# A change to a kernel

A Trainium2 kernel in raw Bass. Each change is traced through the code before it is run; then its result is given, and at the end why.

## The inputs

From the reference program:

~~~python
D_MODEL = 1024
BATCH = 1
SEQ = 128
DEPTH = 2
DEC_BATCH = 1
DEC_SEQ = 512
PAST_LEN = 128
GRID_W = 64
D_CONV = 512
CONV_WIDTH = 31
N_HEADS = 4
HEAD_DIM = 64
V_DIM = 2 * HEAD_DIM
D_QK = N_HEADS * 2 * HEAD_DIM
D_ATTN = N_HEADS * V_DIM
D_MIX = D_CONV + D_ATTN
D_IN = 2 * D_CONV + 2 * D_QK + D_ATTN
N_EXPERTS = 16
EC_FACTOR = 2
D_EXPERT = 1024
ROPE_BASE = 10000.0
ROPE_AXIS = HEAD_DIM // 2
EPS = 1e-6
Q_BLOCK = 128
kernel_name = "hymba_conformer_diffattn_ec_dit_step"
_drawn_inputs = setup_inputs
def setup_inputs(seed: int = 0) -> dict:
    key = jax.random.key(seed)
    ks = jax.random.split(key, 32)
    def nrm(k, shape, scale):
        return jax.random.normal(k, shape, jnp.float32) * scale
    gain = lambda k, shape: 1.0 + nrm(k, shape, 0.01)
    return {
        "x_prompt": nrm(ks[0], (BATCH, SEQ, D_MODEL), 1.0),
        "x_sample": nrm(ks[1], (DEC_BATCH, DEC_SEQ, D_MODEL), 1.0),
        "c": nrm(ks[2], (DEC_BATCH, D_MODEL), 1.0),
        "cache_k": nrm(ks[3], (DEC_BATCH, DEPTH, PAST_LEN, N_HEADS, 2, HEAD_DIM), 1.0),
        "cache_v": nrm(ks[4], (DEC_BATCH, DEPTH, PAST_LEN, N_HEADS, V_DIM), 1.0),
        "c_ctx": nrm(ks[5], (D_MODEL,), 1.0),
        "norm1_g": gain(ks[6], (DEPTH, D_MODEL)),
        "w_mod": nrm(ks[7], (DEPTH, D_MODEL, 6 * D_MODEL), 0.5 * D_MODEL ** -0.5),
        "b_mod": nrm(ks[8], (DEPTH, 6 * D_MODEL), 0.02),
        "w_in": nrm(ks[9], (DEPTH, D_MODEL, D_IN), D_MODEL ** -0.5),
        "conv_w": nrm(ks[10], (DEPTH, CONV_WIDTH, D_CONV), CONV_WIDTH ** -0.5),
        "conv_b": nrm(ks[11], (DEPTH, D_CONV), 0.02),
        "conv_ln_g": gain(ks[12], (DEPTH, D_CONV)),
        "conv_ln_b": nrm(ks[13], (DEPTH, D_CONV), 0.02),
        "lambda_q1": nrm(ks[14], (DEPTH, HEAD_DIM), 0.1),
        "lambda_k1": nrm(ks[15], (DEPTH, HEAD_DIM), 0.1),
        "lambda_q2": nrm(ks[16], (DEPTH, HEAD_DIM), 0.1),
        "lambda_k2": nrm(ks[17], (DEPTH, HEAD_DIM), 0.1),
        "subln_g": gain(ks[18], (DEPTH, V_DIM)),
        "w_out": nrm(ks[19], (DEPTH, D_MIX, D_MODEL), D_MIX ** -0.5),
        "norm2_g": gain(ks[20], (DEPTH, D_MODEL)),
        "w_router": nrm(ks[21], (DEPTH, D_MODEL, N_EXPERTS), D_MODEL ** -0.5),
        "w_gate": nrm(ks[22], (DEPTH, N_EXPERTS, D_MODEL, D_EXPERT), D_MODEL ** -0.5),
        "w_up": nrm(ks[23], (DEPTH, N_EXPERTS, D_MODEL, D_EXPERT), D_MODEL ** -0.5),
        "w_down": nrm(ks[24], (DEPTH, N_EXPERTS, D_EXPERT, D_MODEL), D_EXPERT ** -0.5),
        "final_norm_g": gain(ks[25], (D_MODEL,)),
    }
def setup_inputs(seed=0):
    import zlib
    import numpy as np
    out = dict(_drawn_inputs(seed))
    spreads = {}
    factors = {'norm1_g': 5.74,
     'conv_b': 6.766,
     'conv_ln_g': 8.0,
     'conv_ln_b': 8.0,
     'lambda_k2': 2.717,
     'subln_g': 8.0,
     'norm2_g': 6.4,
     'final_norm_g': 5.554}
    for name, (base, spread) in spreads.items():
        noise = np.random.default_rng([zlib.crc32(name.encode()), seed]).standard_normal(out[name].shape)
        drawn = base * np.exp(spread * noise) if base else spread * noise
        out[name] = __import__('jax').numpy.asarray(drawn.astype(out[name].dtype))
    for name, factor in factors.items():
        out[name] = (out[name] * factor).astype(out[name].dtype)
    return out
~~~

## The kernel

This version passes the check below. Parts that the changes do not touch are left out, as marked.

~~~python
import math
from contextlib import ExitStack
import numpy as np
import concourse.bass as bass
from concourse import mybir
D = 1024
DEPTH = 2
N_CTX, N_LAT, PAST = 128, 512, 128
N_TOK = N_CTX + N_LAT
H, HD = 4, 64
VD = 2 * HD
D_CONV, TAPS = 512, 31
GRID_W = 64
ROPE_BASE, ROPE_AXIS = 10000.0, HD // 2
EXPERTS, D_EXP = 16, 1024
CAP_CTX, CAP_LAT = 2 * N_CTX // EXPERTS, 2 * N_LAT // EXPERTS
CAP = CAP_LAT + CAP_CTX
EPS = 1e-6
P = 128
KD = D // P
TILES = N_TOK // P
# ... lines 22 to 26 left out
BANK = 512
UNIT = KD * BANK
SLOTS = 6
# ... lines 30 to 41 left out
UNIT_SLOTS = ((2, 3, 4, 5, 1, 0), (1, 0, 4, 5, 3, 2))
OUT_SLOTS = ((1, 0), (3, 2))
MOD_LIST = ([(0, m) for m in MOD_ORDER] + [(1, m) for m in MOD_ORDER[:MOD_FIRST]],
            [(1, m) for m in MOD_ORDER[MOD_FIRST:]])
MOD_EARLY = (MOD_FIRST, 0)
MOD_BLOCK = 8
ATT = TILES * H
OUT_TILES = (1, 2, 3, 4, 0)
C_BMOD, C_N1, C_N2, C_CB, C_LG, C_LB, C_SUB, C_ALL = 0, 48, 56, 64, 68, 72, 76, 77
class Signal:
    def __init__(self, sem, per_layer, unit=1):
        self.sem, self.per_layer, self.unit = sem, per_layer, unit
    def at(self, layer, n):
        return self.sem, (n + layer * self.per_layer) * self.unit
def build(nc, x_prompt, x_sample, c, cache_k, cache_v, c_ctx, norm1_g, w_mod, b_mod, w_in, conv_w, conv_b,
          conv_ln_g, conv_ln_b, lambda_q1, lambda_k1, lambda_q2, lambda_k2, subln_g, w_out, norm2_g,
          w_router, w_gate, w_up, w_down, final_norm_g, rope_cos, rope_sin,
          y_prompt, y_sample, new_cache_k, new_cache_v):
    f32, u32 = mybir.dt.float32, mybir.dt.uint32
    ALU, ACT = mybir.AluOpType, mybir.ActivationFunctionType
    AX = mybir.AxisListType.X
    lam_init = [0.8 - 0.6 * math.exp(-0.3 * l) for l in range(DEPTH)]
    ctx = ExitStack()
    with ctx:
        def sb(name, shape, dt=f32):
            return ctx.enter_context(nc.sbuf_tensor(name, shape, dt))
        def signal(name, per_layer=0, unit=1):
            return Signal(ctx.enter_context(nc.semaphore(name)), per_layer, unit)
        x_res = nc.dram_tensor("x_res", (N_TOK, D), f32, kind="Internal").ap()
        x_unit = nc.dram_tensor("x_unit", (N_TOK, D), f32, kind="Internal").ap()
        ring = sb("weight_ring", [P, SLOTS, UNIT])
        free_slots = ring[:, SLOTS - 2:SLOTS, :].rearrange("p s n -> p (s n)")
        mix = sb("mix", [P, KD, N_TOK])
        u_gate = sb("u_gate", [P, CH * U_LEN])
        u = u_gate[:, :].rearrange("p (c n) -> p c n", c=CH)
        gate1 = u_gate[:, 0:2 * D].rearrange("p (v n) -> p v n", v=2)
# ... lines 78 to 85 stand in the diff
        picked_t = v_sb[:, D:D + KD * CAP].rearrange("p (k n) -> p k n", k=KD)
# ... lines 87 to 95 stand in the diff
        acc = free_slots[:, 0:CH * C_LEN].rearrange("p (c n) -> p c n", c=CH)
        o = CH * C_LEN
        rope_tmp = free_slots[:, o:o + H * N_LAT].rearrange("p (b n) -> p b n", b=H)
        prob = free_slots[:, o:o + 4 * N_TOK].rearrange("p (b c n) -> p b c n", b=2, c=2)
        a_row = free_slots[:, o + 4 * N_TOK:o + 6 * N_TOK].rearrange("p (b n) -> p b n", b=2)
        a_col = free_slots[:, o + 6 * N_TOK:o + 7 * N_TOK]
        conv_rstd = rope_tmp[:, 0:2, :].rearrange("p b n -> p (b n)")[:, 0:C_LEN]
        gate1_cols = free_slots[:, 0:2 * D].rearrange("p (v k n) -> p v k n", v=2, k=KD)
# ... lines 104 to 109 stand in the diff
        past_k_t = sb("past_k_t", [P, DEPTH, H, PAST])
        past_v = sb("past_v", [P, DEPTH, H * VD])
        gate2 = sb("gate2", [CAP, D])
        scale2_x = sb("scale2_x", [P, KD, CAP])
        shift2_x = sb("shift2_x", [P, KD, CAP])
        ident = sb("ident", [P, P])
        ones = sb("ones", [P, P])
        conv_cols = sb("conv_cols", [P, DEPTH, TAPS * CH])
        par_cols = sb("par_cols", [P, DEPTH, C_ALL])
        cond_rows = free_slots[0:2 * KD, 0:P]
        conv_rows = free_slots[0:TAPS * CH, P:P + DEPTH * P].rearrange("p (l n) -> p l n", l=DEPTH)
        par_rows = free_slots[0:C_ALL, 3 * P:3 * P + DEPTH * P].rearrange("p (l n) -> p l n", l=DEPTH)
        past_k = x_norm[:, 0:DEPTH * BANK].rearrange("p (l n) -> p l n", l=DEPTH)
        o_tok_flat = o_tok[:, :, :, :].rearrange("p b h n -> p (b h n)")
        lam_rows = o_tok_flat[:, 0:DEPTH * 4 * HD].rearrange("p (l f n) -> p l f n", l=DEPTH, f=4)
        lam_prod = o_tok_flat[:, DEPTH * 4 * HD:DEPTH * 6 * HD].rearrange("p (l f n) -> p l f n", l=DEPTH, f=2)
        cond_silu = sb("cond_silu", [P, KD, STRIP])
        mod_rows = x_tile[:, 0, 0:BANK]
        pair_sum = sb("pair_sum", [P, 2])
        lam_e = sb("lam_e", [P, DEPTH, 2])
        neg_lam = sb("neg_lam", [P, DEPTH])
        sub_cols = sb("sub_cols", [P, DEPTH])
        router = sb("router", [P, DEPTH, KD, EXPERTS])
        mod = sb("mod", [P, DEPTH, 6 * KD, 2])
        scale1 = sb("scale1", [P, DEPTH, KD, 2])
        scale2 = sb("scale2", [P, KD, 2])
        ssq = sb("ssq", [P, TILES + 1])
        mean_sq = sb("mean_sq", [P, TILES + 1])
        rstd = sb("rstd", [P, TILES + 1])
        neg_half = sb("neg_half", [P, TILES])
        eps = sb("eps", [P, 1])
        neg_m = sb("neg_m", [P, 2, 2])
        row_sum = sb("row_sum", [P, 2, 2])
        row_r = sb("row_r", [P, 3, 2])
        row_c = sb("row_c", [P, 2])
        o_ss = sb("o_ss", [P, 2, H])
        o_rstd = sb("o_rstd", [P, 2, H])
        r_max = sb("r_max", [P, 1])
        r_sum = sb("r_sum", [P, 1])
        r_exp = sb("r_exp", [P, EXPERTS])
        aff = sb("aff", [P, EXPERTS])
        pick_space = qk_flat[0:EXPERTS, 4 * D:4 * D + N_TOK + 3 * CAP]
        aff_t = pick_space[:, 0:N_TOK]
        top_v = pick_space[:, N_TOK:N_TOK + CAP]
        top_f = pick_space[:, N_TOK + CAP:N_TOK + 2 * CAP]
        top_i = pick_space[:, N_TOK + 2 * CAP:N_TOK + 3 * CAP].bitcast(u32)
        row_idx = sb("row_idx", [CAP, EXPERTS], u32)
        gsel = sb("gsel", [CAP, EXPERTS])
        ps = ctx.enter_context(nc.psum_tensor("ps", [P, 8, BANK], f32))
        consts_ready = signal("consts_ready")
        cond_loaded = signal("cond_loaded", unit=16)
        rows_loaded = signal("rows_loaded", unit=16)
        misc_loaded = signal("misc_loaded", unit=16)
        setup_transposed = signal("setup_transposed")
        setup_copied = signal("setup_copied")
        cond_ready = signal("cond_ready")
        lam_summed = signal("lam_summed")
        lam_exped = signal("lam_exped")
        lam_ready = signal("lam_ready")
        par_ready = signal("par_ready")
        past_transposed = signal("past_transposed")
        past_copied = signal("past_copied")
# ... lines 172 to 179 stand in the diff
        mod1_ready = signal("mod1_ready", 1)
        mod2_ready = signal("mod2_ready", 1)
        tile_loaded = [signal(f"tile_loaded{t}", 1, 16) for t in range(TILES)]
        x_loaded = [signal(f"x_loaded{b}", 3 - b, 16) for b in range(2)]
        ssq_ready = signal("ssq_ready", 1)
        mean_sq_ready = signal("mean_sq_ready", 1)
        rstd_ready = signal("rstd_ready", 1)
        x_norm_ready = signal("x_norm_ready", TILES)
        x_transposed = signal("x_transposed", TILES)
        h_lo_ready = signal("h_lo_ready", TILES)
        h_hi_ready = signal("h_hi_ready", TILES)
        halo_zero = signal("halo_zero", 1)
        proj_done = signal("proj_done", BLOCKS)
        proj_copied = signal("proj_copied", BLOCKS)
        glu_ready = signal("glu_ready", CH)
        rope_ready = signal("rope_ready", 2)
        conv_ready = signal("conv_ready", CH)
        keys_transposed = signal("keys_transposed", 1)
        keys_copied = signal("keys_copied", 1)
        cache_stored = signal("cache_stored", 2, 16)
        mean_ready = signal("mean_ready", 1)
        centred = signal("centred", CH)
        squared = signal("squared", CH)
        square_used = signal("square_used", CH)
        conv_std_ready = signal("conv_std_ready", 1)
        conv_normed = signal("conv_normed", CH)
        conv_out_ready = signal("conv_out_ready", 1)
        gate_cols_ready = signal("gate_cols_ready", 1)
        gates_transposed = signal("gates_transposed", 2)
        gates_ready = signal("gates_ready", 2)
# ... lines 210 to 223 left out
        out_done = signal("out_done", TILES)
        out_lo_used = signal("out_lo_used", 1)
        x2_ready = signal("x2_ready", TILES)
# ... lines 227 to 229 left out
        residual_written = [signal("residual_written0", 3 + EXPERTS, 16), signal("residual_written1", 2, 16)]
# ... lines 231 to 243 left out
        result_taken = signal("result_taken", 1 + EXPERTS)
        gathered = signal("gathered", EXPERTS + 1, 16)
        picked_transposed = signal("picked_transposed", EXPERTS + 1)
        picked_scaled = signal("picked_scaled", EXPERTS + 1)
        picked_ready = signal("picked_ready", EXPERTS + 1)
        silu_ready = signal("silu_ready", 2 * EXPERTS)
        hid_ready = signal("hid_ready", 2 * EXPERTS)
        result_lo_done = signal("result_lo_done", EXPERTS)
        result_copied = signal("result_copied", 2 * EXPERTS)
        result_back = signal("result_back", EXPERTS)
# ... lines 254 to 259 left out
        def halves(bank):
            return ps[:, bank, 0:BLK * CAP].rearrange("p (f n) -> p f n", f=BLK)
# ... lines 262 to 272 left out
            return BLOCK_LIST.index((i, b))
        def mod_slot(l, u):
            return u if u < MOD_EARLY[l] else MOD_SLOTS[l][u % 2]
        def mod_loads(l, u):
            slots = [mod_slot(j, v) for j in range(DEPTH) for v in range(len(MOD_LIST[j]))]
            n = l * len(MOD_LIST[0]) + u
            return slots[:n + 1].count(slots[n])
        def mod_at(l, n):
            u = n - MOD_BLOCK + MOD_EARLY[l]
            return u if n >= MOD_BLOCK and u < len(MOD_LIST[l]) else None
        def input_rows(t):
            return x_prompt[0] if t == 0 else x_sample[0, (t - 1) * P:t * P, :]
        @block.sync
        def _(sp):
            def rows8(w):
                return w.rearrange("(k p) n -> p k n", p=P)
            def proj_unit(l, i):
                sp.dma_start(ring[:, PROJ_SLOTS[l][i % 2], :].rearrange("p (k n) -> p k n", k=KD),
                             rows8(w_in[l])[:, :, PROJ_ORDER[i] * BANK:(PROJ_ORDER[i] + 1) * BANK])\
                  .then_inc(proj_loaded[i % 2].sem, 16)
            def mod_unit(l, u):
                layer, m = MOD_LIST[l][u]
                sp.dma_start(ring[:, mod_slot(l, u), :].rearrange("p (k n) -> p k n", k=KD),
                             rows8(w_mod[layer])[:, :, m * BANK:(m + 1) * BANK])\
                  .then_inc(mod_loaded[mod_slot(l, u)].sem, 16)
            def out_unit(l, half):
                sp.dma_start(ring[:, OUT_SLOTS[l][half], :].rearrange("p (k n) -> p k n", k=KD // 2),
                             rows8(w_out[l])[:, half * 4:half * 4 + 4, :]).then_inc(out_loaded[half].sem, 16)
            def expert_src(l, e, i):
                w, half = (w_gate, w_up)[i % 2] if i < 4 else w_down, i // 2 if i < 4 else i - 4
                return w[l, e].rearrange("(k p) n -> p k n", p=P)[:, half * 4:half * 4 + 4, :]
# ... lines 304 to 309 stand in the diff
                first, units = MOD_EARLY[l], len(MOD_LIST[l])
                for u in range(first):
                    mod_unit(l, u)
                for i in range(2):
                    if l == 0:
                        sp.wait_ge(*mod_rows_done.at(l, i + 1))
                    else:
                        sp.wait_ge(*expert_used.at(l - 1, 6 * (EXPERTS - 1) + i + 1))
                    proj_unit(l, i)
                for u in range(first, first + 2):
                    if l == 0:
                        sp.wait_ge(*mod_rows_done.at(l, u - 1))
                    else:
                        sp.wait_ge(*expert_used.at(l - 1, 6 * (EXPERTS - 1) + 5 + u))
                    mod_unit(l, u)
                for i in range(2, 4):
                    sp.wait_ge(*proj_done.at(l, block_no(i - 2, BLK - 1) + 1))
                    proj_unit(l, i)
                for n in range(MOD_BLOCK, BLOCKS):
                    u = mod_at(l, n)
                    if u is not None and u + 2 < units:
                        sp.wait_ge(*mod_rows_done.at(l, u + 1))
                        mod_unit(l, u + 2)
                    if n == 3 * BLK - 1:
                        sp.wait_ge(*proj_done.at(l, n + 1))
                        proj_unit(l, 4)
                    if n == 4 * BLK - 1:
                        sp.wait_ge(*proj_done.at(l, n + 1))
# ... lines 338 to 355 stand in the diff
        @block.tensor
        def _(pe):
            pe.wait_ge(*consts_ready.at(0, 2))
            pe.wait_ge(*cond_loaded.at(0, 2))
            nc.tensor.transpose(ps[:, 0, 0:2 * KD], cond_rows, ident[0:2 * KD, 0:2 * KD])\
              .then_inc(setup_transposed.sem, 1)
            pe.wait_ge(*rows_loaded.at(0, 8))
            for l in range(DEPTH):
                nc.tensor.transpose(ps[:, 7, l * TAPS * CH:(l + 1) * TAPS * CH], conv_rows[:, l, :],
                                    ident[0:TAPS * CH, 0:TAPS * CH])
                o = DEPTH * TAPS * CH + l * C_ALL
                last = nc.tensor.transpose(ps[:, 7, o:o + C_ALL], par_rows[:, l, :], ident[0:C_ALL, 0:C_ALL])
            last.then_inc(setup_transposed.sem, 1)
            def past_transposes():
                pe.wait_ge(*misc_loaded.at(0, 4 * DEPTH + 3 * DEPTH + 2))
                for l in range(DEPTH):
                    for h in range(H):
                        last = nc.tensor.transpose(ps[:, 1 + 4 * l, tokens(h)], past_k[:, l, tokens(h)], ident[:])
                last.then_inc(past_transposed.sem, 1)
            pe.wait_ge(*cond_ready.at(0, 1))
            def modulation_rows(l, u):
                pe.wait_ge(mod_loaded[mod_slot(l, u)].sem, 16 * mod_loads(l, u))
                if l + u > 0:
                    pe.wait_ge(*mod_rows_copied.at(l, u))
                w = ring[:, mod_slot(l, u), :].rearrange("p (k n) -> p k n", k=KD)
                for k in range(KD):
                    c = k % 4
                    last = nc.tensor.matmul(ps[c * STRIP:(c + 1) * STRIP, 6, :], cond_silu[:, k, :], w[:, k, :],
                                            start=(k < 4), stop=(k >= 4))
                last.then_inc(mod_rows_done.sem, 1)
            def modulation_cols(l, u):
# ... lines 387 to 408 left out
            for l in range(DEPTH):
# ... lines 410 to 421 left out
                for n, (i, b) in enumerate(BLOCK_LIST):
                    if b == 0:
                        pe.wait_ge(*proj_loaded[i % 2].at(l, i // 2 + 1))
                    w = ring[:, PROJ_SLOTS[l][i % 2], :].rearrange("p (k n) -> p k n", k=KD)
# ... lines 426 to 443 left out
                def conv_squares():
                    for j in range(CH):
# ... lines 446 to 448 left out
                        for c0, c1, bank in ((LAT0, C_LEN, 5), (0, N_CTX, 3)):
                            last = nc.tensor.matmul(ps[:, bank, 0:c1 - c0], ones[:], conv_tmp[:, j % 2, c0:c1],
# ... lines 451 to 456 left out
                w = ring[:, PROJ_SLOTS[l][0], :].rearrange("p (k n) -> p k n", k=KD)
# ... lines 458 to 520 left out
                def o_transposes(t):
                    pe.wait_ge(*o_normed.at(l, t + 1))
                    for h in range(H):
                        last = nc.tensor.transpose(ps[:, 6, tokens(h)], o_tok[:, t % 2, h, :], ident[:])
# ... lines 525 to 546 left out
                def out_tile(i, k0, k1):
# ... lines 548 to 550 left out
                    for k in range(k0, k1):
                        if i == 0 and k % 4 == 0:
                            pe.wait_ge(*out_loaded[k // 4].at(l, 1))
                        w = ring[:, OUT_SLOTS[l][k // 4], :].rearrange("p (k n) -> p k n", k=KD // 2)
# ... lines 555 to 558 left out
                        if i == TILES - 1 and k == 3:
                            last.then_inc(out_lo_used.sem, 1)
                    if k1 == KD:
                        last.then_inc(out_done.sem, 1)
# ... lines 563 to 567 left out
                def logits(i):
# ... lines 569 to 572 left out
                    for k in range(KD):
                        last = nc.tensor.matmul(ps[:, 6, 0:EXPERTS], h2_t[:, k, :], router[:, l, k, :],
                                                start=(k == 0), stop=(k == KD - 1))
                    last.then_inc(logits_done.sem, 1)
                def aff_transpose(i):
# ... lines 578 to 580 left out
                    nc.tensor.transpose(ps[0:EXPERTS, 7, 0:P], aff[:], ident[:]).then_inc(aff_transposed.sem, 1)
# ... lines 582 to 585 left out
                for k in range(KD):
                    last = nc.tensor.transpose(ps[0:CAP, 4 + k // 4, tokens(k % 4)], gate2_cols[:, k, :], ident[:])
# ... lines 588 to 604 left out
                aff_transpose(2)
                out_tile(4, 6, 7)
                aff_transpose(3)
                out_tile(4, 7, KD)
                x2_transposes(4)
                logits(4)
                aff_transpose(4)
                pe.wait_ge(*top_ready.at(l, 1))
                nc.tensor.transpose(ps[0:CAP, 4, 0:EXPERTS], top_f, ident[0:EXPERTS, 0:EXPERTS])
                nc.tensor.transpose(ps[0:CAP, 5, 0:EXPERTS], top_v, ident[0:EXPERTS, 0:EXPERTS])\
                  .then_inc(top_transposed.sem, 1)
                pe.wait_ge(*result_taken.at(l, 1))
                def picked_transposes(e):
                    pe.wait_ge(*gathered.at(l, e + 1))
                    for k in range(KD):
                        last = nc.tensor.transpose(ps[:, 6 + k // 4, (k % 4) * CAP:(k % 4 + 1) * CAP],
                                                   picked[:, tokens(k)], ident[0:CAP, 0:CAP])
                    last.then_inc(picked_transposed.sem, 1)
                def gate_up(e):
                    pe.wait_ge(*picked_ready.at(l, e + 1))
                    for i in range(4):
                        pe.wait_ge(*expert_loaded[i].at(l, e + 1))
                        w = ring[:, UNIT_SLOTS[l][i], :].rearrange("p (k n) -> p k n", k=KD // 2)
                        for f in range(KD):
                            for kk in range(KD // 2):
                                k = (i // 2) * (KD // 2) + kk
                                for c in range(2):
                                    o = f * P + c * HALF
                                    last = nc.tensor.matmul(
                                        ps[c * HALF:(c + 1) * HALF, 2 * (i % 2) + f // BLK,
                                           f % BLK * CAP:(f % BLK + 1) * CAP],
# ... lines 636 to 646 stand in the diff
                                for c in range(2):
                                    o = d * P + c * HALF
                                    last = nc.tensor.matmul(
                                        ps[c * HALF:(c + 1) * HALF, 4 + d // BLK, d % BLK * CAP:(d % BLK + 1) * CAP],
                                        w[:, kk, o:o + HALF], hid[:, k, :],
                                        start=(k == 0 and d % BLK == 0), stop=(k == KD - 1 and d % BLK == BLK - 1))
                            if half == 1 and d == BLK - 1:
                                last.then_inc(result_lo_done.sem, 1)
                        last.then_inc(expert_used.sem, 1)
                def result_transposes(e):
                    pe.wait_ge(*picked_scaled.at(l, e + 2))
                    for k in range(KD):
                        if k % BLK == 0:
                            pe.wait_ge(*result_copied.at(l, 2 * e + k // BLK + 1))
# ... lines 661 to 671 stand in the diff
            for src, at in ((b_mod, C_BMOD), (norm1_g, C_N1), (norm2_g, C_N2), (conv_b, C_CB),
                            (conv_ln_g, C_LG), (conv_ln_b, C_LB), (subln_g, C_SUB)):
                n = src.shape[1] // P
                act.dma_start(par_rows[at:at + n, :, :], src.rearrange("l (k p) -> k l p", p=P))\
                   .then_inc(rows_loaded.sem, 16)
            act.dma_start(conv_rows, conv_w.rearrange("l t (k p) -> (t k) l p", p=P)).then_inc(rows_loaded.sem, 16)
            act.wait_ge(*consts_ready.at(0, 2))
            act.wait_ge(*setup_transposed.at(0, 1))
            nc.scalar.activation(cond_silu[:, :, 0:2].rearrange("p k v -> p v k"),
                                 ps[:, 0, 0:2 * KD].rearrange("p (v k) -> p v k", v=2), ACT.Silu)\
              .then_inc(cond_ready.sem, 1)
            def copy_mod_rows(l, u):
                act.wait_ge(*mod_rows_done.at(l, u + 1))
                if l + u > 0:
                    act.wait_ge(*mod_cols_done.at(l, u))
                nc.scalar.activation(mod_rows, ps[:, 6, :], ACT.Copy).then_inc(mod_rows_copied.sem, 1)
            for l in range(DEPTH):
                def h_hi(t):
                    act.wait_ge(*x_transposed.at(l, t + 1))
                    if t == 0:
                        act.wait_ge(*mod1_ready.at(l, 1))
                    for k in range(4, KD):
                        last = nc.scalar.activation(mix[:, k, tokens(t)], ps[:, 2 * (t % 3) + 1, tokens(k - 4)],
                                                    ACT.Identity, scale=scale1[:, l, k, vec(t):vec(t) + 1],
                                                    bias=mod[:, l, k, vec(t):vec(t) + 1])
                    last.then_inc(h_hi_ready.sem, 1)
                for t in range(TILES):
                    act.wait_ge(*tile_loaded[t].at(l, 1))
                    last = nc.scalar.activation(mix_flat[:, t * D:(t + 1) * D], x_all[:, t, :], ACT.Square,
                                               accum_out=ssq[:, t:t + 1])
# ... lines 702 to 709 left out
                for n, (i, b) in enumerate(BLOCK_LIST):
# ... lines 711 to 717 left out
                    elif i == 1:
                        if b >= 2:
                            act.wait_ge(*glu_ready.at(l, b - 1))
                        nc.scalar.activation(conv_tmp[:, b % 2, LAT0:C_LEN], lat, ACT.Sigmoid)
                        last = nc.scalar.activation(conv_tmp[:, b % 2, 0:N_CTX], con, ACT.Sigmoid)
# ... lines 723 to 729 left out
                def square_conv():
                    for j in range(CH):
# ... lines 732 to 734 left out
                        for c0, c1 in ((0, N_CTX), (LAT0, C_LEN)):
                            last = nc.scalar.activation(conv_tmp[:, j % 2, c0:c1], acc[:, j, c0:c1], ACT.Square)
# ... lines 737 to 803 left out
                for n in range(2):
                    last = nc.scalar.activation(gate2[:, n * BANK:(n + 1) * BANK], ps[0:CAP, 4 + n, :], ACT.Copy)
                last.then_inc(gates_ready.sem, 1)
                def unit_rows(i):
# ... lines 808 to 811 left out
                    nc.scalar.activation(x_norm[:], x_tile[:, i % 2, :], ACT.Square,
                                         accum_out=ssq[:, TILES:TILES + 1]).then_inc(ssq2_ready.sem, 1)
                    act.wait_ge(*rstd2_ready.at(l, i + 1))
                    nc.scalar.activation(x_norm[:], x_tile[:, i % 2, :], ACT.Copy, scale=rstd[:, TILES:TILES + 1])\
# ... lines 816 to 827 left out
                def router_exp(i):
                    act.wait_ge(*r_max_ready.at(l, i + 1))
                    nc.scalar.activation(r_exp[:], ps[:, 6, 0:EXPERTS], ACT.Exp, bias=r_max[:],
# ... lines 831 to 841 left out
                with act.Fori(0, EXPERTS) as e:
                    for half in range(2):
                        act.wait_ge(*expert_used.at(l, e * 6 + 3))
                        nc.scalar.activation(silu_g[:, half, :].rearrange("p (f n) -> p f n", f=BLK),
                                             halves(half), ACT.Silu)\
                          .then_inc(silu_ready.sem, 1)
                    for half in range(2):
                        if half == 0:
                            act.wait_ge(*result_lo_done.at(l, e + 1))
                        else:
                            act.wait_ge(*expert_used.at(l, e * 6 + 6))
                        nc.scalar.activation(result_t[:, half * BLK:(half + 1) * BLK, :], halves(4 + half), ACT.Copy)\
                          .then_inc(result_copied.sem, 1)
            for t in range(TILES):
                act.wait_ge(*tile_loaded[t].at(DEPTH, 1))
                last = nc.scalar.activation(mix_flat[:, t * D:(t + 1) * D], x_all[:, t, :], ACT.Square,
# ... lines 858 to 866 left out
        def _(dve):
# ... lines 868 to 902 left out
            for l in range(DEPTH):
                def take_mod(at, layer, units):
                    lo, n = units[0] * BLK, len(units) * BLK
# ... lines 906 to 913 left out
                nc.vector.tensor_scalar(mean_sq[:, 0:TILES], ssq[:, 0:TILES], 1.0 / D, EPS,
# ... lines 915 to 934 left out
                def glu(b):
                    dve.wait_ge(*proj_copied.at(l, block_no(1, b) + 1))
                    for ucol, col, n in ((HALO, 0, N_CTX), (HALO + LAT0, LAT0, N_LAT)):
                        dst = u[:, b, ucol:ucol + n]
                        last = nc.vector.tensor_tensor(dst, dst, conv_tmp[:, b % 2, col:col + n], ALU.mult)
# ... lines 940 to 997 left out
                first, units = MOD_EARLY[l], len(MOD_LIST[l])
                dve.wait_ge(*mod_cols_done.at(l, units))
# ... lines 1000 to 1006 left out
                for dst, q, src in ((shift2_x, 3, mod[:, l]), (scale2_x, 0, scale2)):
                    cols = src[:, q * KD:(q + 1) * KD, :]
                    nc.vector.tensor_copy(dst[:, :, 0:CAP_LAT], cols[:, :, 1:2].to_broadcast([P, KD, CAP_LAT]))
                    last = nc.vector.tensor_copy(dst[:, :, CAP_LAT:CAP],
                                                 cols[:, :, 0:1].to_broadcast([P, KD, CAP_CTX]))
                last.then_inc(mod2_ready.sem, 1)
                def spread_gates():
# ... lines 1014 to 1019 left out
                    nc.vector.tensor_copy(gate2_cols[:, :, CAP_LAT:CAP],
# ... lines 1021 to 1026 left out
                def o_norm(t):
                    b = t % 2
                    own(step(nc.vector.tensor_tensor(o_sq[:], o_tok[:, b], o_tok[:, b], ALU.mult)))
# ... lines 1030 to 1032 left out
                def o_scale(t):
                    b = t % 2
                    dve.wait_ge(*o_rstd_ready.at(l, t + 1))
                    nc.vector.tensor_tensor(o_tok[:, b], o_tok[:, b],
                                            o_rstd[:, b, :].unsqueeze(2).to_broadcast([P, H, VD]), ALU.mult)\
                      .then_inc(o_normed.sem, 1)
                def take_o(s):
                    dve.wait_ge(*pv_done.at(l, s + 1))
                    nc.vector.tensor_scalar(o_tok[:, (s // H) % 2, s % H, :], ps[:, 7, tokens(1)],
# ... lines 1042 to 1068 left out
                out_tmp = conv_tmp[:, :, :].rearrange("p b n -> p (b n)")[:, 0:D]
                def x2(i):
                    dve.wait_ge(*out_done.at(l, i + 1))
# ... lines 1072 to 1077 left out
                    nc.vector.tensor_tensor(x_tile[:, b, :], x_tile[:, b, :], out_tmp, ALU.add)\
                      .then_inc(x2_ready.sem, 1)
                def mean_square(i):
                    dve.wait_ge(*ssq2_ready.at(l, i + 1))
                    nc.vector.tensor_scalar(mean_sq[:, TILES:TILES + 1], ssq[:, TILES:TILES + 1], 1.0 / D, EPS,
# ... lines 1083 to 1092 left out
                def router_max(i):
                    dve.wait_ge(*logits_done.at(l, i + 1))
                    nc.vector.tensor_reduce(r_max[:], ps[:, 6, 0:EXPERTS], AX, ALU.max, negate=True)\
# ... lines 1096 to 1100 left out
                def take_aff(i):
                    dve.wait_ge(*aff_transposed.at(l, i + 1))
                    nc.vector.tensor_copy(aff_t[:, tokens(OUT_TILES[i])], ps[0:EXPERTS, 7, 0:P])\
# ... lines 1104 to 1146 left out
                nc.vector.tensor_copy(row_idx[:], ps[0:CAP, 4, 0:EXPERTS])
                nc.vector.tensor_copy(gsel[:], ps[0:CAP, 5, 0:EXPERTS]).then_inc(result_taken.sem, 1)
                dve.wait_ge(*result_taken.at(l, 1))
                def modulate_picked(e):
                    dve.wait_ge(*picked_transposed.at(l, e + 1))
                    dst = picked_t.rearrange("p (a k) n -> p a k n", a=2)
                    src = ps[:, 6:8, 0:4 * CAP].rearrange("p a (k n) -> p a k n", k=4)
# ... lines 1154 to 1158 left out
                def gated_hidden(e):
                    for half in range(2):
                        dve.wait_ge(*expert_used.at(l, e * 6 + 4))
                        dve.wait_ge(*silu_ready.at(l, e * 2 + half + 1))
                        nc.vector.tensor_tensor(hid[:, half * BLK:(half + 1) * BLK, :],
                                                silu_g[:, half, :].rearrange("p (f n) -> p f n", f=BLK),
                                                halves(2 + half), ALU.mult).then_inc(hid_ready.sem, 1)
                def gated_result(e):
                    dve.wait_ge(*result_back.at(l, e + 1))
                    dve.wait_ge(*residual_written[0].at(l, e + 3))
                    nc.vector.scalar_tensor_tensor(added, ps[0:CAP, 6:8, :].rearrange("p b n -> p (b n)"),
# ... lines 1170 to 1172 left out
                with dve.Fori(0, EXPERTS) as e:
# ... lines 1174 to 1178 left out
            nc.vector.tensor_scalar(mean_sq[:, 0:TILES], ssq[:, 0:TILES], 1.0 / D, EPS, ALU.mult, ALU.add)\
# ... lines 1180 to 1186 left out
        def _(pool):
# ... lines 1188 to 1203 left out
            def load_x(dst, l, t, loaded):
                src = input_rows(t) if l == 0 else x_res[tokens(t), :]
                pool.dma_start(dst, src).then_inc(loaded.sem, 16)
# ... lines 1207 to 1219 left out
            for l in range(DEPTH):
# ... lines 1221 to 1226 left out
                last.then_inc(halo_zero.sem, 1)
                if l == 0:
                    load_misc()
                pool.wait_ge(*mod_cols_done.at(l, len(MOD_LIST[l])))
                load_x(x_tile[:, 0, :], l, OUT_TILES[0], x_loaded[0])
                pool.wait_ge(*cache_stored.at(l, 2))
                load_x(x_tile[:, 1, :], l, OUT_TILES[1], x_loaded[1])
                def o_inv_sqrt(t):
                    pool.wait_ge(*o_mean_sq_ready.at(l, t + 1))
                    inv_sqrt(o_rstd[:, t % 2, :], o_ss[:, t % 2, :], o_rstd_ready)
                for t in range(TILES):
                    o_inv_sqrt(t)
                for i in range(TILES):
                    b = i % 2
                    pool.wait_ge(*x2_ready.at(l, i + 1))
                    pool.dma_start(x_res[tokens(OUT_TILES[i]), :], x_tile[:, b, :])\
                        .then_inc(residual_written[b].sem, 16)
                    pool.wait_ge(*mean_sq2_ready.at(l, i + 1))
                    inv_sqrt(rstd[:, TILES:TILES + 1], mean_sq[:, TILES:TILES + 1], rstd2_ready)
                    if i + 2 < TILES:
                        pool.wait_ge(*residual_written[b].at(l, i // 2 + 1))
                        pool.wait_ge(*unit_row_ready.at(l, i + 1))
                        load_x(x_tile[:, b, :], l, OUT_TILES[i + 2], x_loaded[b])
                def gather(e):
                    if e > 0:
                        pool.wait_ge(*picked_transposed.at(l, e))
                    at = e % EXPERTS
                    nc.gpsimd.indirect_dma_start(
                        out=picked, out_offset=None, in_=x_unit,
                        in_offset=bass.IndirectOffsetOnAxis(ap=row_idx[:, at:at + 1], axis=0))\
                      .then_inc(gathered.sem, 16)
                pool.wait_ge(*result_taken.at(l, 1))
                pool.wait_ge(*unit_stored.at(l, TILES))
                gather(0)
                if l == DEPTH - 1:
                    pool.dma_start(h2_t.rearrange("p k n -> p (k n)"),
                                   final_norm_g.rearrange("(a n) -> a n", a=1).to_broadcast([P, D]))\
                        .then_inc(gain_loaded.sem, 16)
                gather(1)
                pool.wait_ge(*residual_written[1].at(l, 2))
                for e in range(EXPERTS):
                    pool.wait_ge(*residual_written[0].at(l, 3 + e))
                    pool.wait_ge(*result_taken.at(l, e + 2))
                    nc.gpsimd.indirect_dma_start(
                        out=x_res, out_offset=bass.IndirectOffsetOnAxis(ap=row_idx[:, e:e + 1], axis=0),
                        in_=added, in_offset=None, compute_op=ALU.add)\
                      .then_inc(residual_written[0].sem, 16)
                    if e + 2 <= EXPERTS:
                        gather(e + 2)
                pool.wait_ge(*residual_written[0].at(l, 3 + EXPERTS))
            for t in range(TILES):
                load_x(x_all[:, t, :], DEPTH, t, tile_loaded[t])
            pool.wait_ge(*mean_sq_ready.at(DEPTH, 1))
            inv_sqrt(rstd[:, 0:TILES], mean_sq[:, 0:TILES], rstd_ready)
_INS = ['x_prompt', 'x_sample', 'c', 'cache_k', 'cache_v', 'c_ctx', 'norm1_g', 'w_mod', 'b_mod', 'w_in', 'conv_w',
        'conv_b', 'conv_ln_g', 'conv_ln_b', 'lambda_q1', 'lambda_k1', 'lambda_q2', 'lambda_k2', 'subln_g', 'w_out',
        'norm2_g', 'w_router', 'w_gate', 'w_up', 'w_down', 'final_norm_g']
_OUTS = [((1, N_CTX, D), 'float32'), ((1, N_LAT, D), 'float32'), ((1, DEPTH, N_CTX, H, 2, HD), 'float32'),
         ((1, DEPTH, N_CTX, H, VD), 'float32')]
def rope_constants():
    t = np.arange(N_LAT)
    inv = np.float32(ROPE_BASE) ** (-np.arange(0, ROPE_AXIS, 2, dtype=np.float32) / np.float32(ROPE_AXIS))
    p = np.arange(P)
    pos = np.where((p[:, None] % HD) < ROPE_AXIS, (t // GRID_W)[None, :], (t % GRID_W)[None, :]).astype(np.float32)
    angle = pos * inv[p % (ROPE_AXIS // 2)][:, None].astype(np.float32)
    sign = np.where(p % ROPE_AXIS < ROPE_AXIS // 2, -1.0, 1.0).astype(np.float32)
    return np.cos(angle).astype(np.float32), (np.sin(angle) * sign[:, None]).astype(np.float32)
def kernel(**inputs):
    import numpy as _np
    import concourse.bacc as _bacc
    from concourse import mybir as _mybir
    from concourse.bass_utils import run_bass_kernel_spmd as _run
    nc = _bacc.Bacc("TRN2", target_bir_lowering=False, num_devices=1)
# ... lines 1300 to 1311 left out
~~~

## The check

Each version is built for the chip and then run in the instruction-level simulator with its race detector on. The run must end, and the outputs must be finite and agree with the reference within bounds. A version can fail by a data race, a semaphore race, a deadlock, NaN or inf, wrong values, a read of memory that it has not written, or a refusal by the build. The simulator fills memory that was never written with NaN and refuses most reads of bytes that still belong to an earlier tile. The race detector takes semaphore waits and drains, with what follows from them, as order. Queue order serves between TensorE's matmuls and transposes, except in the row-tile case below; on another engine it does not order a compute instruction's write after an earlier compute instruction's read, whatever the distance. It also counts as data races, when nothing orders them, two engines on one PSUM bank and 32-partition quadrant, reads included; two matmuls from different row tiles of one tiling mode into one bank and quadrant; and two Pool instructions in which different Q7 cores both read or both write the same 16 partitions, the cores being counted from each operand's start partition. A wait on an engine's compute instruction covers its earlier compute instructions. Most reads of SBUF or PSUM bytes last written under another tensor's name are refused, padding included.

## Change 1, to the kernel above

~~~diff
--- before.py
+++ after.py
@@ -78,8 +78,6 @@
         qk = sb("qk", [P, 2, H, N_TOK])
         q_t, k_t = qk[:, 0], qk[:, 1]
         qk_flat = qk[:, :, :, :].rearrange("p a h n -> p (a h n)")
-        picked = qk_flat[0:CAP, 0:D]
-        added = qk_flat[0:CAP, 2 * D:3 * D]
         v_sb = sb("v_sb", [P, TILES * BANK])
         v_tok = v_sb[:, :].rearrange("p (t n) -> p t n", t=TILES)
         h2_t = v_sb[:, 0:D].rearrange("p (k n) -> p k n", k=KD)
@@ -87,9 +85,9 @@
         x_all = qk_flat.rearrange("p (t n) -> p t n", t=TILES)
         mix_flat = mix[:, :, :].rearrange("p k n -> p (k n)")
         hid = mix_flat[:, 0:KD * CAP].rearrange("p (k n) -> p k n", k=KD)
-        silu_g = mix_flat[:, KD * CAP:2 * KD * CAP].rearrange("p (b n) -> p b n", b=2)
-        result_t = mix_flat[:, 2 * KD * CAP:3 * KD * CAP].rearrange("p (k n) -> p k n", k=KD)
+        extra_slots = [qk_flat[:, 0:UNIT], mix_flat[:, D:D + UNIT]]
         x_tile = sb("x_tile", [P, 2, D])
+        picked, added = x_tile[0:CAP, 0, :], x_tile[0:CAP, 1, :]
         x_norm = sb("x_norm", [P, D])
         conv_tmp = sb("conv_tmp", [P, 2, C_LEN])
         key_rows = x_tile[:, 1, 0:BANK]
@@ -104,6 +102,8 @@
         gate2_cols = free_slots[:, o + 7 * N_TOK:o + 7 * N_TOK + KD * CAP].rearrange("p (k n) -> p k n", k=KD)
         assert o + 7 * N_TOK + KD * CAP <= 2 * UNIT and 2 * D <= o
         o_tok = sb("o_tok", [P, 2, H, VD])
+        silu_g = conv_tmp[:, :, :].rearrange("p b n -> p (b n)")[:, 0:KD * CAP].rearrange("p (b n) -> p b n", b=2)
+        result_t = o_tok[:, :, :, :].rearrange("p b h n -> p (b h n)")[:, 0:KD * CAP].rearrange("p (k n) -> p k n", k=KD)
         o_sq = conv_tmp[:, 1, 0:BANK].rearrange("p (h n) -> p h n", h=H)
         cos_sb = sb("cos_sb", [P, N_LAT])
         sin_sb = sb("sin_sb", [P, N_LAT])
@@ -172,8 +172,9 @@
         proj_loaded = [signal(f"proj_loaded{b}", 3 - b, 16) for b in range(2)]
         mod_loaded = [signal(f"mod_loaded{s}", unit=16) for s in range(4)]
         out_loaded = [signal(f"out_loaded{b}", 1, 16) for b in range(2)]
-        expert_loaded = [signal(f"expert_loaded{i}", EXPERTS, 16) for i in range(6)]
+        expert_loaded = [signal(f"expert_loaded{i}", EXPERTS - i // 4, 16) for i in range(6)]
         expert_used = signal("expert_used", 6 * EXPERTS)
+        first_down_loaded = [signal(f"first_down_loaded{h}", 1, 16) for h in range(2)]
         mod_rows_done = signal("mod_rows_done", len(MOD_LIST[0]))
         mod_rows_copied = signal("mod_rows_copied", len(MOD_LIST[0]))
         mod_cols_done = signal("mod_cols_done", len(MOD_LIST[0]))
@@ -304,6 +305,9 @@
             def expert_unit(l, e, i):
                 sp.dma_start(ring[:, UNIT_SLOTS[l][i], :].rearrange("p (k n) -> p k n", k=KD // 2), expert_src(l, e, i))\
                   .then_inc(expert_loaded[i].sem, 16)
+            def first_down_unit(l, half):
+                sp.dma_start(extra_slots[half].rearrange("p (k n) -> p k n", k=KD // 2), expert_src(l, 0, 4 + half))\
+                  .then_inc(first_down_loaded[half].sem, 16)
             sp.dma_start(cond_rows[0:KD, :], c_ctx.rearrange("(k p) -> k p", p=P)).then_inc(cond_loaded.sem, 16)
             sp.dma_start(cond_rows[KD:2 * KD, :], c[0].rearrange("(k p) -> k p", p=P)).then_inc(cond_loaded.sem, 16)
             for l in range(DEPTH):
@@ -338,18 +342,23 @@
                         out_unit(l, 0)
                 sp.wait_ge(*proj_done.at(l, BLOCKS))
                 out_unit(l, 1)
-                for i in range(6):
+                for i in range(4):
                     if i < 2:
                         sp.wait_ge(*mod_rows_done.at(l, units - 1 + i))
                     elif i == 2:
                         sp.wait_ge(*pv_done.at(l, ATT))
                         sp.wait_ge(*gates_transposed.at(l, 2))
-                    elif i == 4:
-                        sp.wait_ge(*out_lo_used.at(l, 1))
-                    elif i == 5:
-                        sp.wait_ge(*out_done.at(l, TILES))
                     expert_unit(l, 0, i)
-                with sp.Fori(1, EXPERTS) as e:
+                first_down_unit(l, 0)
+                sp.wait_ge(*out_lo_used.at(l, 1))
+                expert_unit(l, 1, 4)
+                sp.wait_ge(*out_done.at(l, TILES))
+                first_down_unit(l, 1)
+                expert_unit(l, 1, 5)
+                for i in range(4):
+                    sp.wait_ge(*expert_used.at(l, i + 1))
+                    expert_unit(l, 1, i)
+                with sp.Fori(2, EXPERTS) as e:
                     for i in range(6):
                         sp.wait_ge(*expert_used.at(l, e * 6 + (i - 5)))
                         expert_unit(l, e, i)
@@ -636,11 +645,11 @@
                                         w[:, kk, o:o + HALF], picked_t[:, k, :],
                                         start=(k == 0 and f % BLK == 0), stop=(k == KD - 1 and f % BLK == BLK - 1))
                         last.then_inc(expert_used.sem, 1)
-                def down(e):
+                def down(e, loaded, units):
                     for half in range(2):
-                        pe.wait_ge(*expert_loaded[4 + half].at(l, e + 1))
+                        pe.wait_ge(*loaded[half])
                         pe.wait_ge(*hid_ready.at(l, 2 * e + half + 1))
-                        w = ring[:, UNIT_SLOTS[l][4 + half], :].rearrange("p (k n) -> p k n", k=KD // 2)
+                        w = units[half].rearrange("p (k n) -> p k n", k=KD // 2)
                         for d in range(KD):
                             for kk in range(KD // 2):
                                 k = half * (KD // 2) + kk
@@ -661,11 +670,16 @@
                         last = nc.tensor.transpose(ps[0:CAP, 6 + k // BLK, tokens(k % BLK)], result_t[:, k, :], ident[:])
                     last.then_inc(result_back.sem, 1)
                 picked_transposes(0)
-                with nc.Fori(0, EXPERTS, engines=[mybir.EngineType.PE], hint_back_edge=True) as e:
+                gate_up(0)
+                picked_transposes(1)
+                down(0, [first_down_loaded[half].at(l, 1) for half in range(2)], extra_slots)
+                result_transposes(0)
+                with nc.Fori(1, EXPERTS, engines=[mybir.EngineType.PE], hint_back_edge=True) as e:
                     gate_up(e)
                     pe.wait_ge(*result_taken.at(l, e + 1))
                     picked_transposes(e + 1)
-                    down(e)
+                    down(e, [expert_loaded[4 + half].at(l, e) for half in range(2)],
+                         [ring[:, UNIT_SLOTS[l][4 + half], :] for half in range(2)])
                     result_transposes(e)
         @block.scalar
         def _(act):
~~~

### Trace

1. The hunks in order.
 - Buffers: `picked` and `added` leave `qk_flat` and become `x_tile[0:CAP, 0, :]` and `x_tile[0:CAP, 1, :]`.
 - `extra_slots` is new: `qk_flat[:, 0:UNIT]` and `mix_flat[:, D:D + UNIT]`.
 - `silu_g` moves to `conv_tmp`, `result_t` to `o_tok`.
 - Semaphores: `expert_loaded[4]` and `[5]` get per-layer 15; `first_down_loaded[0..1]` are new.
 - SP: `first_down_unit` is new; expert 0's down weights go to the extra slots, expert 1's units are issued ahead, and the loop starts at 2.
 - PE: `down` takes its waits and weights as arguments; expert 0 is peeled and the loop starts at 1.
 - No Pool, DVE or ACT instruction is edited.

2. Extents. CAP = 64 + 16 = 80 and UNIT = 8*512 = 4096. `qk_flat` has 2*4*640 = 5120 columns. Extra slot 0 takes 0..4095 and `pick_space` takes 4096..4975, so they are disjoint. `mix_flat` has 5120 columns; `hid` takes 0..639 and extra slot 1 takes 1024..5119, which ends exactly at the end. `result_t` needs 640 of `o_tok`'s 1024. `silu_g` needs 640 of `conv_tmp`, of which `out_tmp` already slices 1024. Every new view lies inside one named tensor and starts at partition 0.

3. Does the load into `qk_flat` overwrite live q or k? SP waits `pv_done.at(l, ATT)` at i == 2, before `first_down_unit(l, 0)`. The PE score matmuls feed the probabilities that PV uses, so their reads precede the last PV. `mix_flat` is loaded after `out_done.at(l, TILES)`, the last matmul of the output projection. Both close by these waits, as far as the printed readers go.

4. Load counts. `expert_loaded[4]` is first incremented for expert 1, and 15 loads per layer occur. PE waits `.at(l, e)`: e=1 gives 16, e=8 gives 128, e=15 gives 240; layer 1, e=1 gives (1+15)*16 = 256, the sixteenth load. For i<4 the counts stay 16 per layer: expert 0, expert 1, then 2..15. `first_down_loaded` rises by 16 once per layer and is awaited at 16 and 32. Each count is exact.

5. Ring reuse. In layer 0, unit 4 is slot 1 and `OUT_SLOTS[0][0]` is slot 1, guarded by `out_lo_used`. Unit 5 is slot 0, guarded by `out_done`. In layer 1 they are slots 3 and 2, matching `OUT_SLOTS[1]`. Expert 1, i=0..3, waits `expert_used` 1..4, the four gate/up units of expert 0. The loop at e=2 waits 7..12, which are expert 1's six uses; e=15, i=5 waits 90, the end of expert 14. No load precedes its slot's last use.

6. PE progress. For expert 0: gate_up needs `picked_ready` 1, then picked_transposes(1) needs gathered 2, and Pool's gather(1) waits only `picked_transposed` 1. The dropped wait `result_taken.at(l, 1)` already stands before the definitions. down(0) needs `hid_ready`; result_transposes(0) needs `picked_scaled` 2 and `result_copied`. For e=1 PE waits `result_taken` 2, which the left-out DVE loop is to give after expert 0. The order of PE instructions equals the old one.

7. `silu_g` in `conv_tmp`: the DVE uses of `out_tmp` end before the fifth `x2_ready`. That leads through the x2 store, normalisation, gather and gate_up to `expert_used` 3, which ACT awaits. `result_t` in `o_tok`: PE's o transposes precede `result_lo_done` in PE order, and the next ACT write waits for `result_lo_done` after PE's preceding result_transposes. Both close.

8. `picked` in `x_tile[:, 0]`: who last touches that half? `OUT_TILES` i = 0, 2, 4 use b = 0. At i=4 Pool issues `pool.dma_start(x_res[tokens(OUT_TILES[i]), :], x_tile[:, b, :])` with `residual_written[b]`, the third increment of index 0. It reads all 128 partitions of the half.

9. Is that read awaited before gather(0) writes partitions 0..79 of it? In the i loop the wait is under `if i + 2 < TILES`: i=0 waits `residual_written[0]` 1, i=1 waits `[1]` 1, i=2 waits `[0]` 2; i=3 and i=4 wait for none. Then Pool waits `result_taken.at(l, 1)` and `unit_stored.at(l, TILES)` and runs `gather(0)`. The first covers DVE's selection. The second, by its name and the gather's source `x_unit`, covers the unit row stores. Neither is incremented by the residual store. The first printed wait for its completion is `pool.wait_ge(*residual_written[0].at(l, 3 + e))`, after gather(0) and gather(1).

10. Does sharing Pool's DMA queue order them? The Trainium skill, on DMA, says nothing orders DMAs across the 16 engines and that the kernel author's ordering is the completion semaphore. The store and gather may be split differently over engines, and the detector takes waits as order. So the store's read of `x_tile[0:80, 0, :]` and the gather's write are unordered. In the old layout `picked` lay in `qk`, so no such wait was needed.

11. `added` in `x_tile[:, 1]`: the i=3 store reads that half and gives `residual_written[1]` 2. DVE's gated_result(0) writes `added` after `result_back.at(l, 1)` and `residual_written[0].at(l, 3)`. Does either imply `residual_written[1]` 2? Pool's `pool.wait_ge(*residual_written[1].at(l, 2))` comes after gather(1), and nothing DVE needs for expert 0 is issued after it: `picked_scaled` 2 needs only gather(1). The same index pair is missed, so this is a second unordered write after a DMA read, between DVE and the store.

12. Could a left-out line close both? The ACT body of unit_rows and DVE's x2 are partly hidden. They serve normalisation and the x2 sum, and a wait there for the third store of half 0 and the second of half 1 is not shown. The printed waits on `residual_written` in the i loop order only the row loads.

13. Layer turn: ACT's `mod_rows` writes `x_tile[:, 0, 0:BANK]` in layer 1 after PE's `mod_rows_done`. PE's picked_transposes(16) precedes it, having waited gather 17. Pool loads `x_tile` halves anew after `residual_written[0].at(l, 3 + EXPERTS)`. That closes.

14. Weighing. The weight staging, counts and PE order hold. The relocation of `picked` and `added` onto `x_tile` leaves two accesses without order; gather(0) against the fifth residual store is met first, in layer 0, and gated_result(0) against the fourth store follows. The forecast is a data race. The remaining doubt is a wait hidden in the omitted lines.

Verdict before the run: it fails with a data race (chance of passing: 9 in 100).

### Result

The version failed with a data race.

~~~text
RaceCondition: Single-core race (core 0)
WRITE(x_tile) without proper synchronization with prior op READ(x_tile) that updates residual_written0 to 48, but this WRITE only waited on residual_written0 >= 32. Both are SDMA packets (numbered per (queue, engine) ring, over the whole run, in the order their producers registered them): prior is packets on SWDGE queue 0 (qPoolDynamic) engines 0,1,2,3,4,5,6,7,8,9,10,11,12,13,14,15 (#30 on engine 0); current is packets on SWDGE queue 0 (qPoolDynamic) engines 0,1,2,3,4,5,6,7,8,9,10,11,12,13,14,15 (#31 on engine 0): the two DMAs spray these bytes over their engines differently (or the simulator  [cut]
Prior Instruction I-6996 :  PL DMACopy wait:S[x2_ready]>=5 out=[dt.float32@x_res_set:[[1024, 128], [1, 1024]]] in=[dt.float32@x_tile_set:[[2048, 128], [1, 1024]]] queue=qPoolDynamic mode=Copy oob_is_err=True cce_op=AluOpType.bypass single_packet=False ant_dge_precooked=False  update:S[residual_written0]+=16
Current Instruction I-7003 :  PL DMACopy out=[dt.float32@x_tile_set:[[2048, 80], [1, 1024]]] in=[dt.float32@x_unit_set:[[1024, 640], [1, 1024]], dt.uint32@row_idx_set:[[16, 80], [1, 1]], R[Pool_last_index_7001]] queue=qPoolDynamic mode=Copy oob_is_err=True cce_op=AluOpType.bypass single_packet=False ant_dge_precooked=False  update:S[gathered]+=16
~~~

## Trying a fix

Steps 9 and 10 found it: I-6996 is the fifth residual store, completing `residual_written0` at 48; I-7003 is `gather(0)`, ordered only behind 32. Step 11's `added` slip needs `residual_written[1]` as well. Both waits belong before `gather(0)`. The message is cut after the spraying remark.

~~~diff
--- before.py
+++ after.py
@@ -1272,4 +1272,6 @@
                 pool.wait_ge(*result_taken.at(l, 1))
                 pool.wait_ge(*unit_stored.at(l, TILES))
+                pool.wait_ge(*residual_written[0].at(l, 3))
+                pool.wait_ge(*residual_written[1].at(l, 2))
                 gather(0)
                 if l == DEPTH - 1:
@@ -1278,5 +1280,4 @@
                         .then_inc(gain_loaded.sem, 16)
                 gather(1)
-                pool.wait_ge(*residual_written[1].at(l, 2))
                 for e in range(EXPERTS):
                     pool.wait_ge(*residual_written[0].at(l, 3 + e))
~~~

Both stores finish before `gather(0)`. DVE's first write of `added` then follows through `gathered`, PE's transposes and `result_back`, so it needs no wait of its own. The counts 3 and 2 are reached by stores already issued, and the scatters come later, so neither a deadlock nor a semaphore race should arise. What remains is an access of `x_tile`, `conv_tmp` or `o_tok` in a left-out line that the first fault hid. Chance of passing: 86 in 100.

The patched version passed the check.

The run confirms that the two waits before `gather(0)` suffice in the simulator; the patched version was not run on a chip. The wait for count 3 on `residual_written[0]` cures the fault and gives up the gather's overlap with that store. "Step 11's `added` slip needs `residual_written[1]` as well" is false: DVE's existing wait for the fifth store's full count covers the fourth, and no run tested the moved wait alone.

## Why change 1 failed

The deciding rule, from the Trainium skill's DMA page, is that nothing orders DMAs across the 16 engines. Within one ring a later packet's write does come after an earlier packet's read, but the message says that the store and the gather spray these bytes over their engines differently. So the gather needs a wait for a full completion count that covers the store's read. Before the change `picked` lay in `qk`, which the residual stores do not read, so the early gather was safe. A chip has the same hazard: `x_res` rows could receive gathered rows. The long chain between store and gather makes that unlikely but does not exclude it (not run).

The trace in hindsight. The forecast was right, by the reported cause. Steps 8 to 10 decided it. Recounting finds the numbers right, but step 11, and step 14 where it repeats it, claim too much in calling DVE's write of `added` unordered after the fourth store. DVE waits for the full count of the fifth store, which Pool issues later on the same queue. The Trainium skill's DMA page says that on SWDGE all 16 engines post the increment, and each engine takes its descriptors in ring order. The two stores have the same shape, so the fifth store's full count also covers the fourth store's reads, and the missing wait on `residual_written[1]` does not by itself show a race. The result settles step 12's doubt for half 0: no wait in a left-out line orders `gather(0)` after that store. The first run stopped before it could test the claim about `added`, and the patched version does not test it either, since it moves that wait together with the cure. Steps 3, 7 and 12 leaned partly on left-out lines; the patched version's pass agrees with 3 and 7 as far as the simulator goes.

To carry over. When a buffer that is written moves onto bytes that an earlier DMA reads, list each of those reads, those of the last loop trips that skip the wait included, and find what orders each before the first new write. That can be a wait for its own full completion count, or for the full count of a later DMA on the same queue that posts its increment from every engine the earlier one uses. For a DMA's write, sharing the Pool queue is no substitute where the two DMAs spread the bytes differently over the engines.
